# A change to a kernel

A Trainium2 kernel in raw Bass. Each change is traced through the code before it is run; then its result is given, and at the end why.

## The inputs

From the reference program:

~~~python
D_MODEL = 1024
BATCH = 1
SEQ = 1024
DEPTH = 1
DEC_BATCH = 8
DEC_SEQ = 16
PAST_LEN = 256
CHUNK = 64
MIX_WIDTH = D_MODEL
M_HEADS = 4
R_HEADS = 4
M_WIDTH = MIX_WIDTH // 2
R_WIDTH = MIX_WIDTH - M_WIDTH
M_DH = M_WIDTH // M_HEADS
R_DH = R_WIDTH // R_HEADS
IN_WIDTH = 4 * M_WIDTH + 2 * M_HEADS + 4 * R_WIDTH
I_OFF = 4 * M_WIDTH
F_OFF = I_OFF + M_HEADS
ROPE_BASE = 10000.0
PEER_HEADS = 8
PEER_NKEYS = 128
PEER_NEXP = PEER_NKEYS * PEER_NKEYS
PEER_DQ = 256
PEER_TOPK = 16
PEER_BLOCK = 128
LN_EPS = 1e-5
HEAD_EPS = 1e-6
ALPHA = (2.0 * DEPTH) ** 0.25
BETA = (8.0 * DEPTH) ** -0.25
kernel_name = "hymba_mlstm_retention_peer_stream_step"
F32 = jnp.float32
_drawn_inputs = setup_inputs
def setup_inputs(seed: int = 0) -> dict:
    key = jax.random.key(seed)
    ks = jax.random.split(key, 24)
    nrm = lambda k, shp, s: jax.random.normal(k, shp, F32) * s
    D = D_MODEL
    b_in = nrm(ks[10], (DEPTH, IN_WIDTH), 0.02)
    b_in = b_in.at[:, F_OFF:F_OFF + M_HEADS].add(jnp.linspace(3.0, 6.0, M_HEADS))
    w_in = nrm(ks[9], (DEPTH, D, IN_WIDTH), D ** -0.5)
    vcols = jnp.zeros((IN_WIDTH,), F32).at[2 * M_WIDTH:3 * M_WIDTH].set(1.0)
    vcols = vcols.at[F_OFF + M_HEADS + 2 * R_WIDTH:F_OFF + M_HEADS + 3 * R_WIDTH].set(1.0)
    w_in = w_in * (1.0 + (BETA - 1.0) * vcols)
    return {
        "x_prompt": nrm(ks[0], (BATCH, SEQ, D), 1.0),
        "x_sample": nrm(ks[1], (DEC_BATCH, DEC_SEQ, D), 1.0),
        "c_prompt": nrm(ks[2], (BATCH, D), 1.0),
        "c_sample": nrm(ks[3], (DEC_BATCH, D), 1.0),
        "state_mlstm_C": nrm(ks[4], (DEPTH, DEC_BATCH, M_HEADS, M_DH, M_DH), 0.1),
        "state_mlstm_n": nrm(ks[5], (DEPTH, DEC_BATCH, M_HEADS, M_DH), 0.5),
        "state_mlstm_m": nrm(ks[6], (DEPTH, DEC_BATCH, M_HEADS), 0.5),
        "state_ret_S": nrm(ks[7], (DEPTH, DEC_BATCH, R_HEADS, R_DH, R_DH), 0.1),
        "w_ada": nrm(ks[8], (DEPTH, D, 6 * D), D ** -0.5),
        "b_ada": nrm(ks[11], (DEPTH, 6 * D), 0.02),
        "w_in": w_in,
        "b_in": b_in,
        "head_g": 1.0 + nrm(ks[12], (DEPTH, MIX_WIDTH), 0.02),
        "w_out": nrm(ks[13], (DEPTH, MIX_WIDTH, D), BETA * MIX_WIDTH ** -0.5),
        "ln1_g": 1.0 + nrm(ks[14], (DEPTH, D), 0.02),
        "ln1_b": nrm(ks[15], (DEPTH, D), 0.02),
        "w_pq": nrm(ks[16], (DEPTH, D, PEER_HEADS * PEER_DQ), D ** -0.5),
        "sub_keys": nrm(ks[17], (DEPTH, 2, PEER_NKEYS, PEER_DQ // 2), (PEER_DQ // 2) ** -0.5),
        "expert_u": nrm(ks[18], (DEPTH, PEER_NEXP, D), D ** -0.5),
        "expert_v": nrm(ks[19], (DEPTH, PEER_NEXP, D), BETA * PEER_HEADS ** -0.5),
        "ln2_g": 1.0 + nrm(ks[20], (DEPTH, D), 0.02),
        "ln2_b": nrm(ks[21], (DEPTH, D), 0.02),
    }
def setup_inputs(seed=0):
    import zlib
    import numpy as np
    out = dict(_drawn_inputs(seed))
    spreads = {}
    factors = {'head_g': 63.976, 'ln2_g': 24.513, 'ln2_b': 23.392}
    for name, (base, spread) in spreads.items():
        noise = np.random.default_rng([zlib.crc32(name.encode()), seed]).standard_normal(out[name].shape)
        drawn = base * np.exp(spread * noise) if base else spread * noise
        out[name] = __import__('jax').numpy.asarray(drawn.astype(out[name].dtype))
    for name, factor in factors.items():
        out[name] = (out[name] * factor).astype(out[name].dtype)
    return out
~~~

## The kernel

This version passes the check below. Parts that the changes do not touch are left out, as marked.

~~~python
from contextlib import ExitStack
import concourse.bass as bass
from concourse import mybir
F32 = mybir.dt.float32
U32 = mybir.dt.uint32
F32R = mybir.dt.float32r
ALU = mybir.AluOpType
ACT = mybir.ActivationFunctionType
AX = mybir.AxisListType.X
P = 128
D = 1024
KC = D // P
SEQ, SEQS, SLEN = 1024, 8, 16
NP = SEQ // P
NB = NP + 1
SB = NB - 1
# ... lines 17 to 25 left out
ALPHA = 2.0 ** 0.25
# ... lines 27 to 35 left out
HC = 2 * PH
# ... lines 37 to 78 left out
    ds = [np.where(lows.T, np.exp(lg[h] * np.maximum(diff, 0)), 0) for h in range(H)]
# ... lines 80 to 86 left out
class Order:
    def __init__(self, eng):
        self.eng, self.sem = eng, OWN[eng.engine]
        self.restart()
    def link(self, ins):
        self.n += 1
        ins.then_inc(self.sem, 1)
        self.eng.wait_ge(self.sem, self.n)
    def restart(self):
        self.eng.sem_clear(self.sem)
        self.n = 0
def alone(eng):
    eng.sem_inc(TICK[eng.engine], 1)
TICK, OWN = {}, {}
def build(nc, a, o):
    with ExitStack() as top:
        def sem(name):
            return top.enter_context(nc.semaphore(name))
        def dram(name, shape):
            return nc.dram_tensor(name, shape, F32).ap()
        for eng in (nc.scalar, nc.vector, nc.gpsimd):
            TICK[eng.engine] = sem(f"tick_{len(TICK)}")
        for eng in (nc.vector, nc.gpsimd):
            OWN[eng.engine] = sem(f"order_{len(OWN)}")
        mod_d = dram("mod_d", [9, 6 * D])
        x1_d = dram("x1_d", [NTOK, D])
# ... lines 113 to 125 left out
        with ExitStack() as late:
            def keep(name, shape, dt=F32):
                return late.enter_context(nc.sbuf_tensor(name, shape, dt))
            experts, gates = keep("experts", [P, NG + 1, SLOTS], U32), keep("gates", [P, NG, SLOTS])
            with nc.sbuf_tensor("h2T", [P, KC, TD + P], F32) as h2T:
# ... lines 131 to 133 left out
            acc = keep("acc", [P, NB, D])
# ... lines 135 to 138 left out
def load_mod_rows(eng, dst, mod_d, part, b, done):
    cols = slice(part * D, (part + 1) * D)
    if b < NP:
        eng.dma_start(dst, mod_d[0, cols].partition_broadcast(P)).then_inc(done, 16 * SEQS)
    else:
        for s in range(SEQS):
            eng.dma_start(dst[s * SLEN:(s + 1) * SLEN, :],
                          mod_d[1 + s, cols].partition_broadcast(SLEN)).then_inc(done, 16)
def modulation_phase(nc, a, sem, mod_d, cst, ones, const):
    WCOL = 512
    NCB = 6 * D // WCOL
    NBUF = 3
    ident = const("ident")
    with ExitStack() as ctx:
        def sb(name, shape):
            return ctx.enter_context(nc.sbuf_tensor(name, shape, F32))
# ... lines 155 to 160 left out
        cps = ctx.enter_context(nc.psum_tensor("cps", [P, KC, 9], F32))
        mps = ctx.enter_context(nc.psum_tensor("mod_ps", [9, 2, WCOL], F32))
# ... lines 163 to 205 left out
        def _(pe):
            pe.wait_ge(silu_done, 1)
            pe.wait_ge(in_loaded, 64)
            for k in range(KC):
                mm = pe.transpose(cps[:, k, :], c9[:, k * P:(k + 1) * P], ident[0:9, 0:9])
            mm.then_inc(cT_ps, 1)
            pe.wait_ge(cT_done, 1)
            for c in range(NCB):
# ... lines 214 to 216 left out
                for k in range(KC):
                    mm = pe.matmul(mps[:, c % 2, :], cT[:, k, :], wa[:, c % NBUF, k, :],
                                   start=(k == 0), stop=(k == KC - 1))
                mm.then_inc(prod_done, 1)
def mixer_phase(nc, a, o, sem, mod_d, cst, ones, const, hB, gB):
    _, _, C_p, n_p, m_p, S_p, C_s, n_s, m_s, S_s = o
    ident = const("ident")
    with ExitStack() as ctx:
        def sb(name, shape):
            return ctx.enter_context(nc.sbuf_tensor(name, shape, F32))
        def ps(name, shape):
            return ctx.enter_context(nc.psum_tensor(name, shape, F32))
# ... lines 229 to 234 left out
        G = {n: sb("g_" + n, [P, NB, H]) for n in
# ... lines 236 to 245 left out
        with ExitStack() as c2:
            def sb2(name, shape):
                return c2.enter_context(nc.sbuf_tensor(name, shape, F32))
            NX = 4
            xb = sb2("xb", [P, NX, D])
            sh, sc = sb2("sh", [P, D]), sb2("sc", [P, D])
            st, mv, sd, rs = sb2("st", [P, 2, 2, 6]), sb2("mv", [P, 2, 2]), sb2("sd", [P, 2, 1]), sb2("rs", [P, 2, 1])
            x_in = [sem(f"a_x{i}") for i in range(NX)]
            rows_in = sem("a_rows")
            var_ready, sd_ready, h_ready, hT_ps, hT_done = (sem("a_var"), sem("a_sd"), sem("a_h"), sem("a_hTp"),
# ... lines 256 to 266 left out
            def _(sp):
                for b in range(NB):
# ... lines 269 to 274 left out
                    if b == 1:
                        sp.dma_start(wg[:, :, :], a["w_in"][0, :, GATE0:RET0].rearrange("(k p) n -> p k n", p=P)
                                     ).then_inc(g_in, 16)
                        sp.dma_start(bg[:, :], a["b_in"][0, GATE0:RET0].partition_broadcast(P)).then_inc(g_in, 16)
                        for q in range(SEQS):
                            sp.dma_start(G["mp"][q * SLEN:(q + 1) * SLEN, SB, :],
                                         a["state_mlstm_m"][0, q, :].partition_broadcast(SLEN)).then_inc(g_in, 16)
                sp.dma_start(tab[:, :], a["consts"][:, NKEEP:NCONST]).then_inc(rows_in, 16)
                sp.wait_ge(h_ready, NP)
                sp.wait_ge(rows_in, 16 * (2 * SEQS + 1))
                load_mod_rows(sp, sh[:, :], mod_d, 0, SB, rows_in)
                load_mod_rows(sp, sc[:, :], mod_d, 1, SB, rows_in)
                sp.wait_ge(rows_in, 16 * (4 * SEQS + 1))
            @block.scalar
            def _(act):
                for b in range(NB):
                    act.wait_ge(var_ready, b + 1)
                    act.activation(sd[:, b % 2, :], mv[:, b % 2, 1:2], ACT.Sqrt).then_inc(sd_ready, 1)
# ... lines 293 to 296 left out
            def _(dve):
                own = Order(dve)
                def stats(b):
                    dve.wait_ge(x_in[b % NX], 16 * (b // NX + 1))
                    for i in range(2):
                        ins = dve.bn_stats(st[:, b % 2, i, :], xb[:, b % NX, i * 512:(i + 1) * 512])
                    own.link(ins)
                    own.link(dve.bn_aggr(mv[:, b % 2, :], st[:, b % 2, :, :]))
                    dve.tensor_scalar(mv[:, b % 2, 1:2], mv[:, b % 2, 1:2], LN_EPS, None, ALU.add).then_inc(var_ready, 1)
                stats(0)
                for b in range(NB):
# ... lines 308 to 319 stand in the diff
                    pe.wait_ge(hT_done, b + 1)
                    for k in range(KC):
                        mm = pe.matmul(gps[:, b, :], hT[:, k, b * P:(b + 1) * P], wg[:, k, :],
                                       start=(k == 0), stop=(k == KC - 1))
                    return mm
                for b in range(NB):
                    pe.wait_ge(h_ready, b + 1)
                    if b >= 2:
                        pe.wait_ge(hT_done, b - 1)
                    for k in range(KC):
                        mm = pe.transpose(hold[b % 2][k // 4][:, k % 4, :], xb[:, b % NX, k * P:(k + 1) * P], ident)
                    mm.then_inc(hT_ps, 1)
                    if b == 2:
                        pe.wait_ge(g_in, 16 * (2 + SEQS))
                    if b >= 2:
                        gate_product(b - 2)
                for b in range(NB - 2, NB):
                    mm = gate_product(b)
                mm.then_inc(gate_ps, 1)
        with ExitStack() as c2:
# ... lines 340 to 360 left out
            def _(pe):
# ... lines 362 to 373 left out
                pe.matmul(ends[:, SB, :], const("last", P, P), bR[:, SB, :], start=True, stop=True).then_inc(end_ps, 1)
# ... lines 375 to 378 left out
            def _(act):
# ... lines 380 to 382 left out
                act.activation(g["t"], g["t"], ACT.Ln, bias=1.0).then_inc(ln_ready, 1)
# ... lines 384 to 442 left out
        with ExitStack() as c2:
            def sb2(name, shape):
                return c2.enter_context(nc.sbuf_tensor(name, shape, F32))
# ... lines 446 to 461 left out
            w_in_ = [sem(f"c_w{i}") for i in range(2)]
            cs_in = [sem(f"c_cs{i}") for i in range(2)]
            z_done, z_taken, z_ready = sem("c_z"), sem("c_zt"), sem("c_zr")
# ... lines 465 to 481 left out
            def rounds(eng, body):
                for grp in range(2):
                    with eng.Fori(0, H // 2) as i:
                        body(grp, i)
# ... lines 486 to 492 left out
            def _(sp):
                def body(grp, i):
                    for hh in range(2):
                        head = 4 * grp + 2 * i + hh
                        h = 2 * i + hh
                        sp.wait_ge(z_done, NB * (head + 1))
                        sp.wait_ge(z_taken, NB * (head + 1))
                        for dst, src in weights(hh, grp, h):
                            sp.dma_start(dst, src).then_inc(w_in_[hh], 16)
                        sp.wait_ge(state_free[hh], 2 * grp + i + 1)
                        src = a["state_ret_S"] if grp else a["state_mlstm_C"]
                        sp.dma_start(Cs[:, hh, :, 0:DH],
                                     src[0, :, bass.ds(h, 1), :, :].rearrange("b h d e -> d (b h) e")
                                     ).then_inc(cs_in[hh], 16)
                        if not grp:
                            sp.dma_start(Cs[:, hh, :, DH:VW],
                                     a["state_mlstm_n"][0, :, bass.ds(h, 1), :].rearrange("b h d -> d (b h)").unsqueeze(2),
                                     allow_slow_non_contiguous=True).then_inc(cs_in[hh], 16)
# ... lines 511 to 521 left out
                def body(grp, i):
                    for hh in range(2):
                        n = 36 * grp + 18 * i + NB * hh
                        h = 2 * i + hh
                        oc, on, ocs, ons = (S_p, n_p, S_s, n_s) if grp else (C_p, n_p, C_s, n_s)
                        pool.wait_ge(c_ready, n + NP + 1)
                        alone(pool)
                        pool.dma_start(oc[0, 0, bass.ds(h, 1), :, :].rearrange("h d e -> d (h e)"), C[:, hh, 0:DH]
                                       ).then_inc(stored[hh], 16)
                        if not grp:
                            pool.dma_start(n_p[0, 0, bass.ds(h, 1), :].rearrange("h d -> d h"), C[:, hh, DH:VW],
                                           allow_slow_non_contiguous=True).then_inc(stored[hh], 16)
                        pool.wait_ge(c_ready, n + NB + 1)
                        alone(pool)
                        pool.dma_start(ocs[0, :, bass.ds(h, 1), :, :].rearrange("b h d e -> d (b h) e"),
                                       Cs[:, hh, :, 0:DH]).then_inc(stored[hh], 16)
                        if not grp:
                            pool.dma_start(n_s[0, :, bass.ds(h, 1), :].rearrange("b h d -> d (b h)").unsqueeze(2),
                                           Cs[:, hh, :, DH:VW], allow_slow_non_contiguous=True).then_inc(stored[hh], 16)
                        pool.wait_ge(stored[hh], stores_before(grp, i + 1))
                        pool.sem_inc(state_free[hh], 1)
# ... lines 543 to 596 left out
                def body(grp, i):
                    project(grp, i, 0)
                    for j in range(STEPS):
                        if j + 1 < STEPS:
                            project(grp, i, j + 1)
                        small(grp, i, j)
# ... lines 603 to 606 left out
                def body(grp, i):
                    for j in range(STEPS):
                        n = 36 * grp + 18 * i + j
                        hh, b, pb = j // NB, j % NB, j % 2
                        head = 4 * grp + 2 * i + hh
                        vw = DH if grp else VW
                        act.wait_ge(qk_done, n + 1)
                        if b == SB:
                            for s in range(SEQS):
                                act.activation(qTs[:, s, s * SLEN:(s + 1) * SLEN], qk_ps[:, 0, s * SLEN:(s + 1) * SLEN],
                                               ACT.Copy)
                        act.activation(qT[:, :, :], qk_ps[:, 0:2, :], ACT.Copy).then_inc(qk_copied, 1)
                        if not grp:
                            act.wait_ge(mrow_done, n + 1)
                            alone(act)
                            act.activation(dm[:, :], m_ps[:, 0, :], ACT.Exp,
                                           bias=G["a"][:, b, bass.ds(2 * i + hh, 1)]).then_inc(dm_ready, 1)
                        act.activation(gB[:, b, bass.ds(head * DH, DH)], zc[:, pb, 2 * DH:3 * DH],
                                       ACT.Copy)
                        act.wait_ge(num_done, n + 1)
                        act.wait_ge(c_ready, n + 1)
                        alone(act)
                        scale = (const("interR", H * (b == SB), H)[:, bass.ds(2 * i + hh, 1)] if grp
                                 else G["inter"][:, b, bass.ds(2 * i + hh, 1)])
                        act.activation(xo[:, 0:vw], xo_ps[:, 0:vw], ACT.Copy, scale=scale).then_inc(inter_ready, 1)
                rounds(act, body)
            @block.vector
            def _(dve):
# ... lines 635 to 703 left out
                def body(grp, i):
                    own.restart()
                    for j in range(STEPS):
                        step(grp, i, j)
                rounds(dve, body)
def output_phase(nc, a, sem, mod_d, x1_d, h2_d, const, hB, gB):
    ident = const("ident")
    NH = 2 * H
    with ExitStack() as ctx:
        def sb(name, shape):
            return ctx.enter_context(nc.sbuf_tensor(name, shape, F32))
        wo = sb("wo", [P, KC, D])
        hg, l1g, l1b = sb("hg", [P, D]), sb("l1g", [P, D]), sb("l1b", [P, D])
        g1, sc2, sh2 = sb("g1", [P, D]), sb("sc2", [P, D]), sb("sh2", [P, D])
        xb = sb("xo_x", [P, 2, D])
        y = sb("y", [P, D])
        eps = sb("eps", [P, 2])
        yT = sb("yT", [P, KC, P])
        x1 = sb("x1", [P, 2, D])
        h2 = sb("h2", [P, 2, D])
        st, mv, sd = sb("st3", [P, NH, 6]), sb("mv3", [P, NH, 2]), sb("sd3", [P, NH])
        st2, mv2, sd2 = sb("st32", [P, 2, 6]), sb("mv32", [P, 2]), sb("sd32", [P, 1])
        tps = [ctx.enter_context(nc.psum_tensor(f"t3{i}", [P, 4, P], F32)) for i in range(2)]
        ops = [ctx.enter_context(nc.psum_tensor(f"o3{i}", [P, D], F32)) for i in range(2)]
        w_in_, rows_in, x_in = sem("d_w"), sem("d_rows"), [sem("d_x0"), sem("d_x1")]
# ... lines 729 to 731 left out
        eps_ready, var_ready, sd_ready = sem("d_eps"), sem("d_var"), sem("d_sd")
        x1_ready, h2_ready = sem("d_x1r"), sem("d_h2")
# ... lines 734 to 753 left out
        def _(pool):
# ... lines 755 to 762 left out
            for b in range(NB):
# ... lines 764 to 766 left out
                pool.wait_ge(h2_ready, b + 1)
                pool.dma_start(x1_d[rows, :], x1[:, b % 2, :]).then_inc(stored[b % 2], 16)
# ... lines 769 to 772 left out
        def _(act):
            def root(n, dst, var, which):
                act.wait_ge(var_ready, n)
                act.activation(dst, var, ACT.Sqrt, bias=eps[:, which:which + 1]).then_inc(sd_ready, 1)
# ... lines 777 to 783 left out
            for b in range(NB):
                act.activation(gB[:, b, MW:D], gB[:, b, MW:D], ACT.Silu).then_inc(sig_ready, 1)
            act.wait_ge(eps_ready, 2)
# ... lines 787 to 801 left out
        def _(pe):
            for b in range(NB):
                pe.wait_ge(y_ready, b + 1)
                for k in range(KC):
                    mm = pe.transpose(tps[k // 4][:, k % 4, :], y[:, k * P:(k + 1) * P], ident)
                mm.then_inc(yT_ps, 1)
                pe.wait_ge(yT_done, b + 1)
                if b == 0:
                    pe.wait_ge(w_in_, 64)
                if b >= 2:
                    pe.wait_ge(x1_ready, b - 1)
                for c in range(2):
                    for k in range(KC):
                        mm = pe.matmul(ops[b % 2][:, c * 512:(c + 1) * 512], yT[:, k, :],
                                       wo[:, k, c * 512:(c + 1) * 512], start=(k == 0), stop=(k == KC - 1))
                mm.then_inc(o_done, 1)
        @block.vector
        def _(dve):
            own = Order(dve)
            asked = [0]
            def ask(ins):
                asked[0] += 1
                ins.then_inc(var_ready, 1)
                return asked[0]
            def stats(src):
                for i in range(2):
# ... lines 828 to 837 stand in the diff
                own.link(ins)
                for h in range(NH):
                    ins = dve.bn_aggr(mv[:, h, :], st[:, h, :])
                return ask(ins)
            def heads(n, b):
                dve.wait_ge(sd_ready, n)
                own.link(dve.reciprocal(sd[:, :], sd[:, :]))
                if b >= 1:
                    dve.wait_ge(yT_ps, b)
                for h in range(NH):
                    cols = slice(h * DH, (h + 1) * DH)
                    ins = dve.tensor_scalar(y[:, cols], hB[:, b, cols], mv[:, h, 0:1], sd[:, h:h + 1],
                                            ALU.subtract, ALU.mult)
# ... lines 851 to 856 left out
            for b in range(NB):
                xv, hv = x1[:, b % 2, :], h2[:, b % 2, :]
                if b >= 2:
                    dve.wait_ge(stored[b % 2], 32 * (b // 2))
                dve.wait_ge(rows_in, 16 * (3 if b < NP else 6) * SEQS)
                dve.wait_ge(o_done, b + 1)
                own.link(dve.tensor_tensor(hv, ops[b % 2][:, :], g1[:, :], ALU.mult))
                dve.wait_ge(x_in[b % 2], 16 * (b // 2 + 1))
                ins = dve.scalar_tensor_tensor(hv, xb[:, b % 2, :], ALPHA, hv, ALU.mult, ALU.add)
                ins.then_inc(x1_ready, 1)
                dve.wait_ge(x1_ready, b + 1)
# ... lines 868 to 882 stand in the diff
    QUADS = P // 4
    with ExitStack() as ctx:
        def sb(name, shape, dt=F32):
            return ctx.enter_context(nc.sbuf_tensor(name, shape, dt))
        wq = sb("wq", [P, KC, HC * P])
        keysT = sb("keysT", [P, 2, P])
        h2 = sb("r_h2", [P, D])
        qT = sb("r_qT", [P, HC, P])
        S, S2 = sb("r_S", [P, HC, NK]), sb("r_S2", [P, HC, NK])
# ... lines 892 to 894 left out
        sv, si, sif = sb("sv", [P, HC, TOPK]), sb("si", [P, HC, TOPK], U32), sb("sif", [P, HC, TOPK])
# ... lines 896 to 905 left out
        qps = [ctx.enter_context(nc.psum_tensor(f"q4{i}", [P, 4, P], F32)) for i in range(2)]
        sps = ctx.enter_context(nc.psum_tensor("s4", [P, HC, NK], F32))
        wps = [ctx.enter_context(nc.psum_tensor(f"w4{i}", [P, 4, NK], F32)) for i in range(2)]
        w_in_, keys_in, kT_ps, kT_done = [sem(f"r_w{i}") for i in range(4)], sem("r_keys"), sem("r_kTp"), sem("r_kT")
        blk_in, h2T_ps, h2T_done, q_ps, q_done, s_ps, s_done, s_free = (
# ... lines 911 to 916 left out
            [sem("r_ws0"), sem("r_ws1")])
        block = ctx.enter_context(nc.Block())
        def rounds(eng, body):
            body(0, 1, True, False)
            with eng.Fori(1, ND) as b:
# ... lines 922 to 929 stand in the diff
        def _(sp):
            sp.dma_start(keys, a["sub_keys"][0].rearrange("c n d -> n c d")).then_inc(keys_in, 16)
            sp.dma_start(h2[:, :], h2_d[0:P, :]).then_inc(blk_in, 16)
            for j in range(4):
                cols = slice(4 * j * P, 4 * (j + 1) * P)
                sp.dma_start(wq[:, :, cols], a["w_pq"][0, :, cols].rearrange("(k p) n -> p k n", p=P)
                             ).then_inc(w_in_[j], 16)
            sp.wait_ge(h2T_ps, 1)
            sp.dma_start(h2[:, :], h2_d[P:2 * P, :]).then_inc(blk_in, 16)
            def body(b, slot, dense, table):
                if not (isinstance(b, int) and b + 2 >= NB):
                    sp.wait_ge(h2T_ps, b + 2)
                    sp.dma_start(h2[:, :], h2_d[bass.ds((b + 2) * P, P), :]).then_inc(blk_in, 16)
                if table:
                    for half in range(2):
                        sp.wait_ge(w_done, QUADS * (b - 1) + QUADS // 2 * (half + 1))
                        sp.dma_start(weight_d[:, :, bass.ds((b - 1) * P + half * HP, HP)].rearrange("i j t -> j i t"),
                                     stage[:, half, :, :]).then_inc(w_stored[half], 16)
            rounds(sp, body)
# ... lines 949 to 951 left out
        def _(pe):
            def front(b, slot, q):
                if q == 0:
                    pe.wait_ge(blk_in, 16 * b + 16)
                if q < 2:
                    for k in range(4):
                        at = (4 * q + k) * P
# ... lines 959 to 974 stand in the diff
                    if g == 0:
                        pe.wait_ge(q_done, 4 * b + 4)
                        pe.wait_ge(s_done, b)
                    for hc in range(4 * g, 4 * g + 4):
                        mm = pe.matmul(sps[:, hc, :], qT[:, hc, :], keysT[:, hc % 2, :], start=True, stop=True)
                    if g == 3:
                        mm.then_inc(s_ps, 1)
            pe.wait_ge(keys_in, 16)
            for c in range(2):
                mm = pe.transpose(qps[0][:, c, :], keys[:, c, :], ident)
# ... lines 985 to 992 stand in the diff
                    if table:
                        n = QUADS * (b - 1) + q
                        pe.wait_ge(hotJ_ready, n + 1)
                        pe.wait_ge(hotJ3_ready, n + 1)
                        pe.wait_ge(hotI_ready, n + 1)
                        if q >= 2:
                            pe.wait_ge(w_done, n - 1)
                        for t in range(4):
                            mm = pe.matmul(wps[q % 2][:, t, :], hotJ[:, q % 2, t, :], hotI[:, q % 2, t, :],
                                           start=True, stop=True)
                        mm.then_inc(w_ps, 1)
                    if slot is not None:
                        front(b + 1, slot, q)
                if dense:
                    pe.wait_ge(pick_ready, b + 1)
                    for c in range(3):
                        mm = pe.transpose(qps[0][:, c, :], pick[:, c, :], ident)
                    mm.then_inc(pickT_ps, 1)
                    pe.wait_ge(pickT_done, b + 1)
                    pe.wait_ge(w_done, QUADS * b)
            rounds(pe, body)
        @block.scalar
        def _(act):
            def front(b, slot, q):
                if q == 1:
                    act.wait_ge(h2T_ps, b + 1)
                    alone(act)
# ... lines 1020 to 1028 stand in the diff
                act.wait_ge(s_ps, b + 1)
                act.wait_ge(s_free, b)
                alone(act)
                for i in range(2):
                    cp = act.activation(S[:, 8 * i:8 * i + 8, :], sps[:, 8 * i:8 * i + 8, :], ACT.Copy)
                cp.then_inc(s_done, 1)
            act.wait_ge(kT_ps, 1)
            act.activation(keysT[:, :, :], qps[0][:, 0:2, :], ACT.Copy).then_inc(kT_done, 1)
# ... lines 1037 to 1039 left out
            def scaled(b, q):
                act.wait_ge(hotI_raw, QUADS * (b - 1) + q + 1)
                for t in range(4 * q, 4 * q + 4):
                    hot = hotI[:, q % 2, t % 4, :]
                    ins = act.activation(hot, hot, ACT.Copy, scale=pickT[:, 2, t:t + 1])
                ins.then_inc(hotI_ready, 1)
            def body(b, slot, dense, table):
                for q in range(QUADS):
                    if q == EXP0:
                        act.wait_ge(tv_ready, b + 1)
                        act.activation(gate, gate, ACT.Exp).then_inc(gexp, 1)
                    if table:
                        for nxt in ((0, 1) if q == 0 else (q + 1,)):
                            if nxt < QUADS:
                                scaled(b, nxt)
                        if q % (QUADS // 2) == 0:
                            act.wait_ge(w_stored[q // (QUADS // 2)], 16 * (b - 1))
                            alone(act)
                        act.wait_ge(w_ps, QUADS * (b - 1) + q + 1)
                        at = 4 * q % HP
                        act.activation(stage[:, 4 * q // HP, :, at:at + 4].rearrange("j i t -> j t i"),
                                       wps[q % 2][:, :, :], ACT.Copy).then_inc(w_done, 1)
                    if slot is not None:
                        front(b + 1, slot, q)
                if slot is not None:
                    scores(b + 1)
                if dense:
                    act.wait_ge(pickT_ps, b + 1)
                    act.activation(pickT[:, :, :], qps[0][:, 0:3, :], ACT.Copy).then_inc(pickT_done, 1)
# ... lines 1069 to 1083 left out
        def _(dve):
# ... lines 1085 to 1104 left out
            def body(b, slot, dense, table):
                own.restart()
                quads = iter(range(QUADS))
                def hot(count):
                    for q in range(QUADS):
                        if not table or count == 0:
                            return
                        q = next(quads, None)
                        if q is None:
                            return
                        count -= 1
                        if q == 0:
                            dve.wait_ge(pickT_done, b)
                        if q >= 2:
                            dve.wait_ge(w_ps, QUADS * (b - 1) + q - 1)
                        dve.tensor_scalar(hotJ[:, q % 2, 3, :], iota, pickT[:, 1, 4 * q + 3:4 * q + 4], None,
                                          ALU.is_equal).then_inc(hotJ3_ready, 1)
                        dve.tensor_tensor(hotI[:, q % 2, :, :], iota.unsqueeze(1).broadcast_to([P, 4, NK]),
                                          pickT[:, 0, 4 * q:4 * q + 4].unsqueeze(2).broadcast_to([P, 4, NK]),
                                          ALU.is_equal).then_inc(hotI_raw, 1)
                selections = [0]
                def between():
# ... lines 1127 to 1133 stand in the diff
                dve.tensor_copy(sif[:, :, :], si[:, :, :])
                v = sv[:, :, :].rearrange("p (h c) k -> p h c k", c=2)
                f = sif[:, :, :].rearrange("p (h c) k -> p h c k", c=2)
                shape = [P, PH, TOPK, TOPK]
                for dst, i0, i1, nj in ((cand[:, :, 0:4 * TOPK], 0, 4, TOPK), (cand[:, :, 4 * TOPK:NC], 4, TOPK, 4)):
                    part_shape = [P, PH, i1 - i0, nj]
                    ins = dve.tensor_tensor(dst.rearrange("p h (i j) -> p h i j", j=nj),
                                            v[:, :, 0, i0:i1].unsqueeze(3).broadcast_to(part_shape),
                                            v[:, :, 1, 0:nj].unsqueeze(2).broadcast_to(part_shape), ALU.add)
                own.link(ins)
                top16(tv, ti, cand, spare, PH, between)
                dve.tensor_tensor(gate, tv[:, :, :], tv[:, :, 0:1].broadcast_to([P, PH, TOPK]),
                                  ALU.subtract).then_inc(tv_ready, 1)
                hot(1)
# ... lines 1148 to 1153 left out
                own.link(dve.scalar_tensor_tensor(i, j, -12.0, i, ALU.add, ALU.max))
                own.link(dve.tensor_scalar(t, i, 4.0, 48.0, ALU.mult, ALU.add))
                own.link(dve.scalar_tensor_tensor(t, i, 16.0, t, ALU.mult, ALU.min))
                own.link(dve.tensor_tensor(j, place, t, ALU.subtract))
# ... lines 1158 to 1174 left out
                dve.sem_inc(s_free, 1)
# ... lines 1176 to 1187 left out
                dve.sem_inc(pick_ready, 1)
            dve.memset(experts[:, NG:NG + 1, :], 0)
            rounds(dve, body)
def expert_phase(nc, a, sem, h2_d, weight_d, const, h2T, h2T_parts, experts, gates, acc):
    ident = const("ident")
    GS = 4
    RS = NK // NG
# ... lines 1195 to 1197 left out
    NU = len(UNITS)
    VB = 4
    HT = TD // 2
    with ExitStack() as ctx:
        def sb(name, shape, dt=F32):
            return ctx.enter_context(nc.sbuf_tensor(name, shape, dt))
# ... lines 1204 to 1214 left out
        tps = ctx.enter_context(nc.psum_tensor("t5", [P, KC, P], F32))
        aps = [ctx.enter_context(nc.psum_tensor(f"a5{i}", [P, HT], F32)) for i in range(2)]
        vps = [ctx.enter_context(nc.psum_tensor(f"v5{i}", [P, 512], F32)) for i in range(VB)]
# ... lines 1218 to 1223 left out
        used = sem("x_used")
        block = ctx.enter_context(nc.Block())
        @block.sync
        def _(sp):
            with sp.Fori(0, NG) as g:
                sp.wait_ge(used, 2 * SLOTS * g)
                sp.dma_start(h2, h2_d[bass.ds(g * P + TD, P), :].rearrange("t (k p) -> t k p", p=P)).then_inc(h2_in, 16)
                for s in range(RS):
                    n, par = RS * g + s, s % 2
# ... lines 1233 to 1257 left out
        def _(pe):
            def products(g, s, lo, hi):
                gp = (s // GS + 1) % 2
                for u in range(lo, hi):
# ... lines 1262 to 1264 left out
                    for q in range(GS):
                        if u == 0:
                            pe.wait_ge(w_ready, 2 * RS * g + 2 * GS * (s // GS) + 2 * q + 2)
                        mm = pe.matmul(vps[(NU * (s // GS) + u) % VB][:, :], w[:, gp, q, t * P:(t + 1) * P],
# ... lines 1269 to 1274 left out
            with pe.Fori(0, NG) as g:
                for s in range(RS):
                    n, par = RS * g + s, s % 2
                    pe.wait_ge(u_in[par], 16 * (RS // 2) * g + 16 * (s // 2 + 1))
                    pe.wait_ge(u_lo, n)
                    for k in range(KC):
                        mm = pe.transpose(tps[:, k, :], ub[:, par, k * P:(k + 1) * P], ident)
# ... lines 1282 to 1286 left out
                    for c in range(2):
                        pe.wait_ge(gelu_done, 2 * n + c + 1)
                        for up, hp in ((0, 0), (0, 1), (1, 0)):
                            if c == 0 and up:
                                pe.wait_ge(u_lo, n + 1)
                            for k in range(KC):
                                mm = pe.matmul(aps[c][:, :], uT[:, up, k, :], hT[hp][:, k, c * HT:(c + 1) * HT],
# ... lines 1294 to 1298 left out
        def _(act):
            act.sem_inc(gelu_done, 2)
            act.activation(hT[0][:, :, :], h2T[:, :, 0:TD], ACT.Copy).then_inc(hi_done, 1)
            with act.Fori(0, NG) as g:
                for s in range(RS):
                    n, par = RS * g + s, s % 2
# ... lines 1305 to 1316 left out
        def _(dve):
            own = Order(dve)
            def take(g, s, u):
                t, h = UNITS[u]
                dve.wait_ge(v_ps, NU * (RS // GS) * g + NU * (s // GS) + u + 1)
                dst = acc[:, t, h * 512:(h + 1) * 512]
                dve.tensor_tensor(dst, vps[(NU * (s // GS) + u) % VB][:, :], dst, ALU.add).then_inc(v_taken, 1)
            def gathered(g, k):
# ... lines 1325 to 1332 left out
                dst = acc[:, bass.ds(g + ND, 1), :]
                src = ring[:, r:r + 1, :]
                if k == SLOTS:
                    dve.tensor_scalar(dst, src, wk, None, ALU.mult).then_inc(used, 1)
                else:
                    dve.wait_ge(used, 2 * SLOTS * g + k + RING)
                    dve.scalar_tensor_tensor(dst, src, wk, dst, ALU.mult, ALU.add).then_inc(used, 1)
# ... lines 1340 to 1345 left out
            dve.memset(acc[:, 0:ND, :], 0.0).then_inc(v_taken, VB)
            dve.sem_inc(uT_ps, 2)
# ... lines 1348 to 1350 left out
            with dve.Fori(0, NG) as g:
                own.restart()
                dve.tensor_copy(ev[:, :].unsqueeze(1), experts[:, bass.ds(g, 1), :]).then_inc(ev_ready, 1)
                dve.wait_ge(h2_in, 16 * g + 16)
                for s in range(RS):
                    n, par = RS * g + s, s % 2
                    if s == RS // 2:
                        dve.wait_ge(used, 2 * SLOTS * g + SLOTS + RING)
                        alone(dve)
                        dve.tensor_copy(eu[:, :].unsqueeze(1), experts[:, bass.ds(g + 1, 1), :]).then_inc(eu_ready, 1)
                        dve.wait_ge(wgelu_done, g + 1)
                        alone(dve)
                        own.link(dve.tensor_tensor(wgt[:, :].unsqueeze(1), wgt[:, :].unsqueeze(1),
                                                   gates[:, bass.ds(g, 1), :], ALU.mult))
                    dve.wait_ge(uT_done, n + 1)
                    dve.tensor_tensor(uT[:, 1, :, :], tps[:, :, :], uT[:, 0, :, :].bitcast(F32), ALU.subtract
# ... lines 1367 to 1372 left out
                    for c in range(2):
                        cols = slice(c * HT, (c + 1) * HT)
                        if c == 0:
                            dve.wait_ge(wt_in[par], 16 * (RS // 2) * g + 16 * (s // 2 + 1))
                        dve.wait_ge(gelu_done, 2 * n + c + 3)
                        dve.tensor_tensor(w[:, s // GS % 2, s % GS, cols], ga[:, cols], wt[:, par, cols], ALU.mult
                                          ).then_inc(w_ready, 1)
            for u in range(NU):
                take(NG, 0, u)
            dve.wait_ge(used, 2 * SLOTS * NG + RING)
# ... lines 1383 to 1475 stand in the diff
_OUTS = [(1, SEQ, D), (SEQS, SLEN, D), (1, 1, H, DH, DH), (1, 1, H, DH), (1, 1, H), (1, 1, H, DH, DH),
         (1, SEQS, H, DH, DH), (1, SEQS, H, DH), (1, SEQS, H), (1, SEQS, H, DH, DH)]
def kernel(**inputs):
    import numpy as np
    import concourse.bacc as bacc
# ... lines 1481 to 1492 left out
~~~

## The check

Each version is built for the chip and then run in the instruction-level simulator with its race detector on. The run must end, and the outputs must be finite and agree with the reference within bounds. A version can fail by a data race, a semaphore race, a deadlock, NaN or inf, wrong values, a read of memory that it has not written, or a refusal by the build. The simulator fills memory that was never written with NaN and refuses most reads of bytes that still belong to an earlier tile. The race detector takes semaphore waits and drains, with what follows from them, as order. Queue order serves between TensorE's matmuls and transposes, except in the row-tile case below; on another engine it does not order a compute instruction's write after an earlier compute instruction's read, whatever the distance. It also counts as data races, when nothing orders them, two engines on one PSUM bank and 32-partition quadrant, reads included; two matmuls from different row tiles of one tiling mode into one bank and quadrant; and two Pool instructions in which different Q7 cores both read or both write the same 16 partitions, the cores being counted from each operand's start partition. A wait on an engine's compute instruction covers its earlier compute instructions. Most reads of SBUF or PSUM bytes last written under another tensor's name are refused, padding included.

## Change 1, to the kernel above

~~~diff
--- before.py
+++ after.py
@@ -308,12 +308,12 @@
                     if b + 1 < NB:
                         stats(b + 1)
                     xv = xb[:, b % NX, :]
+                    dve.wait_ge(rows_in, 16 * (2 * SEQS if b < NP else 4 * SEQS + 1))
+                    dve.wait_ge(var_ready, b + 1)
+                    own.link(dve.scalar_tensor_tensor(xv, xv, mv[:, b % 2, 0:1], sc[:, :], ALU.subtract, ALU.mult))
                     dve.wait_ge(sd_ready, b + 1)
                     own.link(dve.reciprocal(rs[:, b % 2, :], sd[:, b % 2, :]))
-                    own.link(dve.tensor_scalar(xv, xv, mv[:, b % 2, 0:1], rs[:, b % 2, :], ALU.subtract, ALU.mult))
-                    dve.wait_ge(rows_in, 16 * (2 * SEQS if b < NP else 4 * SEQS + 1))
-                    own.link(dve.tensor_tensor(xv, xv, sc[:, :], ALU.mult))
-                    dve.tensor_tensor(xv, xv, sh[:, :], ALU.add).then_inc(h_ready, 1)
+                    dve.scalar_tensor_tensor(xv, xv, rs[:, b % 2, :], sh[:, :], ALU.mult, ALU.add).then_inc(h_ready, 1)
             @block.tensor
             def _(pe):
                 def gate_product(b):
@@ -828,10 +828,12 @@
                     ins = dve.bn_stats(st2[:, i, :], src[:, i * 512:(i + 1) * 512])
                 own.link(ins)
                 return ask(dve.bn_aggr(mv2[:, :], st2[:, :, :]))
-            def normalise(n, dst, src):
+            def normalise(n, dst, src, scale, shift):
+                dve.wait_ge(var_ready, n)
+                own.link(dve.scalar_tensor_tensor(dst, src, mv2[:, 0:1], scale[:, :], ALU.subtract, ALU.mult))
                 dve.wait_ge(sd_ready, n)
                 own.link(dve.reciprocal(sd2[:, :], sd2[:, :]))
-                own.link(dve.tensor_scalar(dst, src, mv2[:, 0:1], sd2[:, :], ALU.subtract, ALU.mult))
+                return dve.scalar_tensor_tensor(dst, dst, sd2[:, :], shift[:, :], ALU.mult, ALU.add)
             def heads_stats(b):
                 for h in range(NH):
                     ins = dve.bn_stats(st[:, h, :], hB[:, b, h * DH:(h + 1) * DH])
@@ -868,15 +870,11 @@
                 n1 = stats(hv)
                 if b + 2 < NB:
                     nh = heads_stats(b + 2)
-                normalise(n1, xv, hv)
-                own.link(dve.tensor_tensor(xv, xv, l1g[:, :], ALU.mult))
-                own.link(dve.tensor_tensor(xv, xv, l1b[:, :], ALU.add))
+                own.link(normalise(n1, xv, hv, l1g, l1b))
                 n2 = stats(xv)
                 if b + 2 < NB:
                     heads(nh, b + 2)
-                normalise(n2, hv, xv)
-                own.link(dve.tensor_tensor(hv, hv, sc2[:, :], ALU.mult))
-                dve.tensor_tensor(hv, hv, sh2[:, :], ALU.add).then_inc(h2_ready, 1)
+                normalise(n2, hv, xv, sc2, sh2).then_inc(h2_ready, 1)
                 dve.wait_ge(h2_ready, b + 1)
 def routing_phase(nc, a, sem, h2_d, weight_d, const, h2T, experts, gates):
     ident, iota = const("ident"), const("iota")
@@ -922,8 +920,9 @@
                 body(b, b + 1, True, True)
             for b in range(ND, NB):
                 body(b, ND if b < SB else None, False, b == ND)
-        Q0 = 4
-        S0 = Q0 + HC + 2
+        Q0 = 3
+        QN = 6
+        S0 = Q0 + -(-HC * KC // QN)
         EXP0 = 22
         PACE = 5
         @block.sync
@@ -959,16 +958,17 @@
                         mm = pe.transpose(qps[q][:, k, :], h2[:, at:at + P], ident)
                     if q == 1:
                         mm.then_inc(h2T_ps, 1)
-                hc = q - Q0
-                if 0 <= hc < HC:
-                    if hc == 0:
+                for m in range(max(0, QN * (q - Q0)), min(HC * KC, QN * (q - Q0 + 1))):
+                    hc, k = m // KC, m % KC
+                    if m == 0:
                         pe.wait_ge(h2T_done, b + 1)
-                    if hc >= 8 and hc % 4 == 0:
+                    if hc >= 8 and m % (4 * KC) == 0:
                         pe.wait_ge(q_done, 4 * b + hc // 4 - 1)
-                    for k in range(KC):
-                        mm = pe.matmul(qps[hc // 4 % 2][:, hc % 4, :], wq[:, k, hc * P:(hc + 1) * P],
-                                       h2T[:, k, bass.ds(slot * P, P)], start=(k == 0), stop=(k == KC - 1))
-                    if hc % 4 == 3:
+                    if isinstance(b, int) and b == 0 and m % (4 * KC) == 0:
+                        pe.wait_ge(w_in_[hc // 4], 16)
+                    mm = pe.matmul(qps[hc // 4 % 2][:, hc % 4, :], wq[:, k, hc * P:(hc + 1) * P],
+                                   h2T[:, k, bass.ds(slot * P, P)], start=(k == 0), stop=(k == KC - 1))
+                    if m % (4 * KC) == 4 * KC - 1:
                         mm.then_inc(q_ps, 1)
                 g = q - S0
                 if 0 <= g < 4:
@@ -985,8 +985,6 @@
             mm.then_inc(kT_ps, 1)
             pe.wait_ge(kT_done, 1)
             for q in range(QUADS):
-                if 0 <= q - Q0 < HC and (q - Q0) % 4 == 0:
-                    pe.wait_ge(w_in_[(q - Q0) // 4], 16)
                 front(0, 0, q)
             def body(b, slot, dense, table):
                 for q in range(QUADS):
@@ -1020,9 +1018,9 @@
                     for i in range(2):
                         cp = act.activation(h2T[:, 4 * i:4 * i + 4, bass.ds(slot * P, P)], qps[i][:, :, :], ACT.Copy)
                     cp.then_inc(h2T_done, 1)
-                hc = q - Q0
-                if 0 <= hc < HC and hc % 4 == 3:
-                    j = hc // 4
+                for j in range(4):
+                    if not QN * (q - Q0) < (j + 1) * 4 * KC <= QN * (q - Q0 + 1):
+                        continue
                     act.wait_ge(q_ps, 4 * b + j + 1)
                     act.activation(qT[:, 4 * j:4 * j + 4, :], qps[j % 2][:, :, :], ACT.Copy).then_inc(q_done, 1)
             def scores(b):
@@ -1127,7 +1125,6 @@
                     selections[0] += 1
                     if selections[0] % PACE == 0:
                         hot(1)
-                hot(1)
                 dve.wait_ge(s_done, b + 1)
                 alone(dve)
                 top16(sv, si, S, S2, HC, between)
@@ -1383,93 +1380,72 @@
             dve.wait_ge(v_taken, NU * (NK // GS + 1) + VB)
 def final_phase(nc, a, o, sem, mod_d, x1_d, acc):
     y_p, y_s = o[0], o[1]
+    NZ = 3
     with ExitStack() as ctx:
         def sb(name, shape):
             return ctx.enter_context(nc.sbuf_tensor(name, shape, F32))
         l2g, l2b, eps = sb("l2g", [P, D]), sb("l2b", [P, D]), sb("f_eps", [P, 1])
-        x1, g2, z = sb("f_x1", [P, 2, D]), sb("f_g2", [P, 2, D]), sb("f_z", [P, 2, D])
-        st, mv, sd = sb("f_st", [P, 2, 2, 6]), sb("f_mv", [P, 2, 2]), sb("f_sd", [P, 2])
-        g2_in, rows_in, blk_in = sem("f_g2"), sem("f_rows"), [sem("f_in0"), sem("f_in1")]
-        x_used, var_ready, sd_ready, z_ready, y_stored, eps_ready = (
-            sem("f_used"), sem("f_var"), sem("f_sd"), sem("f_z"), [sem("f_st0"), sem("f_st1")], sem("f_eps"))
+        x1, g2, z = sb("f_x1", [P, NZ, D]), sb("f_g2", [P, 2, D]), sb("f_z", [P, NZ, D])
+        st, mv, sd = sb("f_st", [P, 2, 2, 6]), sb("f_mv", [P, NB, 2]), sb("f_sd", [P, NB])
+        g2_in, rows_in, blk_in = sem("f_g2"), sem("f_rows"), [sem(f"f_in{i}") for i in range(NZ)]
+        x_used, var_ready, sd_ready, z_ready, eps_ready = (
+            sem("f_used"), sem("f_var"), sem("f_sd"), sem("f_z"), sem("f_eps"))
+        y_stored = [sem(f"f_st{i}") for i in range(NZ)]
         block = ctx.enter_context(nc.Block())
-        def rounds(eng, body):
-            with eng.Fori(0, NP // 2) as r:
-                for par in range(2):
-                    body(r * 2 + par, r, par)
-            body(SB, NP // 2, 0)
         @block.sync
         def _(sp):
-            sp.sem_inc(x_used, 2)
+            sp.dma_start(x1[:, 0, :], x1_d[0:P, :]).then_inc(blk_in[0], 16)
             load_mod_rows(sp, g2[:, 0, :], mod_d, 5, 0, g2_in)
-            load_mod_rows(sp, g2[:, 1, :], mod_d, 5, SB, g2_in)
-            def body(b, r, par):
-                sp.wait_ge(x_used, b + 1)
-                sp.dma_start(x1[:, par, :], x1_d[bass.ds(b * P, P), :]).then_inc(blk_in[par], 16)
-            rounds(sp, body)
+            for b in range(1, NB):
+                if b >= NZ:
+                    sp.wait_ge(x_used, b - NZ + 1)
+                sp.dma_start(x1[:, b % NZ, :], x1_d[b * P:(b + 1) * P, :]).then_inc(blk_in[b % NZ], 16)
+                if b == 1:
+                    for dst, src in ((l2g, "ln2_g"), (l2b, "ln2_b")):
+                        sp.dma_start(dst[:, :], a[src][0].partition_broadcast(P)).then_inc(rows_in, 16)
+                    load_mod_rows(sp, g2[:, 1, :], mod_d, 5, SB, g2_in)
         @block.gpsimd
         def _(pool):
-            own = Order(pool)
             pool.memset(eps[:, :], LN_EPS).then_inc(eps_ready, 1)
-            pool.dma_start(l2g[:, :], a["ln2_g"][0].partition_broadcast(P)).then_inc(rows_in, 16)
-            pool.dma_start(l2b[:, :], a["ln2_b"][0].partition_broadcast(P)).then_inc(rows_in, 16)
-            pool.wait_ge(rows_in, 32)
-            def body(b, r, par):
-                own.restart()
+            for b in range(NB):
                 pool.wait_ge(z_ready, b + 1)
-                alone(pool)
-                own.link(pool.tensor_tensor(z[:, par, :], z[:, par, :], l2g[:, :], ALU.mult))
-                own.link(pool.tensor_tensor(z[:, par, :], z[:, par, :], l2b[:, :], ALU.add))
-                if isinstance(b, int):
-                    pool.dma_start(y_s.rearrange("b t d -> (b t) d"), z[:, par, :]).then_inc(y_stored[par], 16)
-                else:
-                    alone(pool)
-                    pool.dma_start(y_p[0, bass.ds(b * P, P), :], z[:, par, :]).then_inc(y_stored[par], 16)
-            rounds(pool, body)
-            pool.wait_ge(y_stored[0], 16 * (NB // 2 + 1))
-            pool.wait_ge(y_stored[1], 16 * (NB // 2))
+                dst = y_p[0, b * P:(b + 1) * P, :] if b < NP else y_s.rearrange("b t d -> (b t) d")
+                pool.dma_start(dst, z[:, b % NZ, :]).then_inc(y_stored[b % NZ], 16)
+            for i in range(NZ):
+                pool.wait_ge(y_stored[i], 16 * len(range(i, NB, NZ)))
         @block.scalar
         def _(act):
             act.wait_ge(eps_ready, 1)
-            def body(b, r, par):
+            for b in range(NB):
                 act.wait_ge(var_ready, b + 1)
-                act.activation(sd[:, par:par + 1], mv[:, par, 1:2], ACT.Sqrt, bias=eps[:, :]).then_inc(sd_ready, 1)
-            rounds(act, body)
+                act.activation(sd[:, b:b + 1], mv[:, b, 1:2], ACT.Sqrt, bias=eps[:, :]).then_inc(sd_ready, 1)
         @block.vector
         def _(dve):
             own = Order(dve)
-            def add(b, r, par, before, which=0):
-                v = z[:, par, :]
-                dve.wait_ge(blk_in[par], 16 * r + 16)
-                if before is not None:
-                    dve.wait_ge(y_stored[par], 16 * before)
-                    alone(dve)
-                own.link(dve.tensor_tensor(z[:, par:par + 1, :], acc[:, bass.ds(b, 1), :],
-                                           g2[:, which:which + 1, :], ALU.mult))
-                own.link(dve.scalar_tensor_tensor(v, x1[:, par, :], ALPHA, v, ALU.mult, ALU.add))
+            def add(b):
+                v = z[:, b % NZ, :]
+                if b >= NZ:
+                    dve.wait_ge(y_stored[b % NZ], 16 * (b // NZ))
+                dve.wait_ge(g2_in, 16 * SEQS * (2 if b == SB else 1))
+                own.link(dve.tensor_tensor(v, acc[:, b, :], g2[:, b // NP, :], ALU.mult))
+                dve.wait_ge(blk_in[b % NZ], 16 * (b // NZ + 1))
+                own.link(dve.scalar_tensor_tensor(v, x1[:, b % NZ, :], ALPHA, v, ALU.mult, ALU.add))
                 dve.sem_inc(x_used, 1)
                 for i in range(2):
-                    ins = dve.bn_stats(st[:, par, i, :], v[:, i * 512:(i + 1) * 512])
+                    ins = dve.bn_stats(st[:, b % 2, i, :], v[:, i * 512:(i + 1) * 512])
                 own.link(ins)
-                dve.bn_aggr(mv[:, par, :], st[:, par, :, :]).then_inc(var_ready, 1)
-            def normalise(b, par):
+                dve.bn_aggr(mv[:, b, :], st[:, b % 2, :, :]).then_inc(var_ready, 1)
+                dve.wait_ge(var_ready, b + 1)
+            add(0)
+            dve.wait_ge(rows_in, 32)
+            for b in range(NB):
+                if b + 1 < NB:
+                    add(b + 1)
+                v = z[:, b % NZ, :]
                 dve.wait_ge(sd_ready, b + 1)
-                alone(dve)
-                v = z[:, par, :]
-                own.link(dve.reciprocal(sd[:, par:par + 1], sd[:, par:par + 1]))
-                dve.tensor_scalar(v, v, mv[:, par, 0:1], sd[:, par:par + 1], ALU.subtract, ALU.mult).then_inc(z_ready, 1)
-            def body(r, which):
-                add(r * 2 + 1, r, 1, r)
-                normalise(r * 2, 0)
-                add(r * 2 + 2, r + 1, 0, r + 1, which)
-                normalise(r * 2 + 1, 1)
-            dve.wait_ge(g2_in, 2 * 16 * SEQS)
-            add(0, 0, 0, None)
-            with dve.Fori(0, NP // 2 - 1) as r:
-                own.restart()
-                body(r, 0)
-            body(NP // 2 - 1, 1)
-            normalise(SB, 0)
+                own.link(dve.scalar_tensor_tensor(v, v, mv[:, b, 0:1], l2g[:, :], ALU.subtract, ALU.mult))
+                own.link(dve.reciprocal(sd[:, b:b + 1], sd[:, b:b + 1]))
+                dve.scalar_tensor_tensor(v, v, sd[:, b:b + 1], l2b[:, :], ALU.mult, ALU.add).then_inc(z_ready, 1)
 _INS = ["x_prompt", "x_sample", "c_prompt", "c_sample", "state_mlstm_C", "state_mlstm_n", "state_mlstm_m",
         "state_ret_S", "w_ada", "b_ada", "w_in", "b_in", "head_g", "w_out", "ln1_g", "ln1_b", "w_pq", "sub_keys",
         "expert_u", "expert_v", "ln2_g", "ln2_b"]
~~~

### Trace

1. Hunks in order.
- Mixer LN: `tensor_scalar`, two `tensor_tensor` become two `scalar_tensor_tensor` around the reciprocal; touches `xb`, `mv`, `rs`, `sc`, `sh`, and waits on `rows_in`, `var_ready`, `sd_ready`.
- Output phase: `normalise` takes `scale, shift`; touches `x1`, `h2`, `mv2`, `sd2`, and `l1g/l1b` or `sc2/sh2`.
- Routing: `Q0` 4→3, `QN = 6`, `S0` 22→25; query matmuls are spread over `m`; the `w_in_` wait moves inside `front`; the scalar copy's trigger changes; one `hot(1)` is removed.
- Final phase: unrolled, with `NZ = 3` slots for `x1` and `z`, `mv`/`sd` per block, row loads moved to the sync queue, and the gain and bias moved to the Vector engine.

2. Mixer LN, arithmetic and `mv`. The old form is ((x−mean)·rs)·sc+sh; the new one is ((x−mean)·sc)·rs+sh, the same value. `stats(b)` links `bn_aggr`, so column 0 is ready, and `wait_ge(var_ready, b + 1)` covers the add on column 1. Can `stats(b+2)`, run in trip b+1, overwrite `mv[b%2]` too early? Its Vector reader in trip b is linked, and the Sqrt reader is covered by `sd_ready`. Closed.

3. Mixer LN, `rs`. It is now read by the last, unlinked instruction. The reciprocal of trip b+2 rewrites `rs[b%2]`. In between, trip b+1 runs `stats(b+2)`, whose `own.link(ins)` waits on a later Vector instruction and so covers the earlier read. For b = 7 to 8 the slot differs. `sc` and `sh` are reloaded only after `sp.wait_ge(h_ready, NP)`, after all reads. At b = 8 the Vector engine waits for 16·33 = 528, which the sync engine reaches after h_ready = 8, itself given by trip 7. No cycle.

4. Output phase. Order per block: `stats(hv)` asks n1, `heads_stats` asks n1+1, `normalise(n1)`, `stats(xv)` asks n1+2. The first write to `xv` is earlier than before; the old store is covered by `stored[b % 2]`, 32·(b//2), at the top of the trip. `mv2` is rewritten only after the linked read. `sd2` is rewritten by the scalar engine after n2's `bn_aggr`, which follows the linked last read of `normalise(n1)`; in the second use `wait_ge(h2_ready, b + 1)` covers it. All operands are SBUF and the scalars are [P,1], so they are legal. Closed.

5. Routing counts. HC·KC = 128, so S0 = 3 + 22 = 25. q=3 gives m 0..5; q=8 gives 30..35; q=13 gives 60..65; q=19 gives 96..101; q=24 gives 126,127; q=25 is empty. `q_ps` rises at m = 31, 63, 95, 127, thus q = 8, 13, 18, 24. The scalar test for j=0 is 6(q−3) < 32 ≤ 6(q−2), so q=8; j=3 is 126 < 128 ≤ 132, so q=24. They agree. Scores run at q = 25..28, inside QUADS = 32.

6. Routing order. m=64 waits for `q_done` 4b+1, given by the scalar copy at q=8; m=96 waits for 4b+2, from the copy at q=13, which needs m=63 issued earlier in that same q. No cycle. A group for one `hc` now spans two quads; does anything hit its bank in the meantime? Between quads only `wps` is written; `sps` starts after m=127, and `pick` uses `qps[0]` after that. PSUM's `first_mm` clears bits for a whole bank, as the Trainium skill's PSUM page says, but earlier groups in the bank are finished. The `w_in_` wait at m = 0, 32, 64, 96 uses hc//4 = 0..3 and only for integer b = 0, which is the prologue. Closed.

7. Removed `hot(1)`. `hot` takes quads in sequence and holds its own `pickT_done` wait, so a later first call is still ordered. Do enough calls occur before the Vector engine needs `gexp`, since the scalar engine reaches `EXP0 = 22` only after `scaled(22)`, which needs 23 hots? The other calls and the wait for `gexp` lie in lines left out, as does `top16`. The printed lines decide nothing; a small risk of deadlock remains.

8. Final phase, slots. `x1` slot b%3 for b=3 waits for `x_used` 1, raised after the linked read in `add(0)`; b=8 waits for 6, which is `add(5)`. Each `blk_in[i]` has one load in flight: slot 0 is b=0,3,6, waits 16, 32, 48. `z`: `add(3)` waits for `y_stored[0]` 16, the store of block 0, whose `z_ready` came in trip 0. `mv` and `sd` are per block, and `st` is covered by the `var_ready` wait. `rows_in` 32 is the total of its two loads. Closed.

9. Final phase, `g2_in`. Sync issues `load_mod_rows(sp, g2[:, 0, :], mod_d, 5, 0, g2_in)`: b=0 < NP, one DMA adding 16·8 = 128. At b == 1 it issues `load_mod_rows(sp, g2[:, 1, :], mod_d, 5, SB, g2_in)`: eight DMAs adding 16 each, also 128. Does sync wait between them? The loop's only wait is under `if b >= NZ`, so b=3 at the earliest. All nine are in flight together.

10. The Vector engine in `add(0)` does `dve.wait_ge(g2_in, 16 * SEQS * (2 if b == SB else 1))`, that is 128, then reads `g2[:, 0, :]`. Can the eight others alone meet 128? 8·16 = 128: yes. The DMA page states that two DMAs on one queue are not ordered and that two in flight sharing a semaphore let such a wait pass before the first has landed. The removed text waited for `2 * 16 * SEQS`, the full total, before the first read. Elsewhere, as in the mixer, sync waits for the whole count before reusing `rows_in`. Nothing closes this one.

11. Weighing. Space grows by about 8 KiB in a phase holding `acc` at 36 KiB and some 40 KiB of its own, which is no concern. The fault in step 10 follows from order alone, so the detector should meet it whatever the timing: the 128 wait can be met by different increments. The read of `g2[:, 0, :]` is also unordered with its DMA as a consequence, so a data-race label is the second choice. The hot count of step 7 is an unseen, weaker risk that would strike earlier as a deadlock. The forecast is a semaphore race on `g2_in`.

Verdict before the run: it fails with a semaphore race (chance of passing: 14 in 100).

### Result

The version failed with a semaphore race.

~~~text
SemaphoreRace: DVE (I-17638) waits for semaphore $243 f_g2 >= 128, which can be met by SP (I-17564) (incremented it to 128) and also by SP (I-17568) (incremented it to 144), SP (I-17569) (incremented it to 160), SP (I-17570) (incremented it to 176), SP (I-17571) (incremented it to 192), SP (I-17572) (incremented it to 208), SP (I-17573) (incremented it to 224), SP (I-17574) (incremented it to 240), SP (I-17575) (incremented it to 256): on hardware the wait may pass after either.
~~~

## Trying a fix

Steps 9 and 10 found this fault: I-17564 is the broadcast load for `g2[:, 0, :]`, and I-17568 to I-17575 are the eight for `g2[:, 1, :]`. The repair can order those eight after the first 128; a sync wait needs no further semaphore.

~~~diff
--- before.py
+++ after.py
@@ -1404,4 +1404,5 @@
                     for dst, src in ((l2g, "ln2_g"), (l2b, "ln2_b")):
                         sp.dma_start(dst[:, :], a[src][0].partition_broadcast(P)).then_inc(rows_in, 16)
+                    sp.wait_ge(g2_in, 16 * SEQS)
                     load_mod_rows(sp, g2[:, 1, :], mod_d, 5, SB, g2_in)
         @block.gpsimd
~~~

With the wait, only I-17564 can supply the first 128, and the eight later increments come after the one counted, so they cannot race. The sync wait depends on no other engine, so it adds no cycle. The other shared counts, `rows_in`, `blk_in` and `y_stored`, are waited for in full or ordered through a consumer. What remains is a fault hidden by this one. Chance of passing: 88 in 100.

The patched version passed the check.

The pass bears out the cause and leaves no reported fault; it was not run on a chip. The added wait cures the fault and keeps the change. It gives up an overlap: sync holds the eight loads, and the `x1` loads from block 2 on, until block 0's gate row has landed. The count could also be mended by waiting for the full total, `2 * 16 * SEQS`, before the first read.

## Why change 1 failed

The rule is on the DMA skill page: when two DMAs in flight share one semaphore, a wait can pass before the first has landed. Where a wait counts a DMA's increment, increments that it does not count are safe only if ordered after the wait or after those it counted. The starting kernel shared the semaphore safely, as `dve.wait_ge(g2_in, 2 * 16 * SEQS)` took the full total.

By the skill page a chip could read block 0's gate row before it landed; not run.

The trace in hindsight. Steps 9 and 10 decided it.

Step 4 has one false count: "`stats(xv)` asks n1+2". For b = 7 and 8 the test `if b + 2 < NB` fails, `heads_stats` does not ask, and the value is n1+1. The orders drawn there still hold, as `normalise(n2, ...)` takes the returned number.

Step 7 rested on left-out lines, but it is false that the other calls all lie in them: `hot(1)` is printed in `between` and after `tv_ready`; how often `between` runs is not printed. Its deadlock doubt over the removed `hot(1)` is settled for the simulator, because the patched version leaves that removal in place and passes; on a chip it is not run. The data race that step 11 ranked second was not what the message reported.

To carry over. When a wait on a DMA semaphore takes less than the full total, as when a wait for the total is split, check whether other DMAs that may be in flight on that semaphore can make up any part of the partial count. If they can, wait for the full total, issue the later DMAs only after the partial count is reached, or give them their own semaphore.
